# A change to a kernel

A Trainium2 kernel in raw Bass. Each change is traced through the code before it is run; then its result is given, and at the end why.

## The inputs

From the reference program:

~~~python
D_MODEL = 1024
BATCH = 1
SEQ = 256
DEPTH = 2
CHUNK = 64
N_META = 16
N_MIXERS = 2
EPS = 1e-6
GLA_HEADS = 4
GLA_KEY = D_MODEL // 2
GLA_DK = GLA_KEY // GLA_HEADS
GLA_DV = D_MODEL // GLA_HEADS
GLA_GATE_RANK = 16
GLA_TAU = 16.0
GLA_IN = 2 * GLA_KEY + 2 * D_MODEL
ATT_HEADS = 8
ATT_HEAD_DIM = D_MODEL // ATT_HEADS
KV_LATENT = 256
IDX_HEADS = 8
IDX_DIM = 64
TOPK_MAX = 256
Q_BLOCK = 128
DSA_IN = ATT_HEADS * ATT_HEAD_DIM + KV_LATENT + IDX_HEADS * IDX_DIM + IDX_DIM + IDX_HEADS
REL_BUCKETS = 32
REL_MAX_DIST = 128
D_FF = -(-(8 * D_MODEL) // (3 * 256)) * 256
N_GLA = (DEPTH + 1) // 2
N_DSA = DEPTH // 2
PAD = Q_BLOCK - N_META
N_A_LAYERS = DEPTH // 2
N_B_LAYERS = DEPTH - N_A_LAYERS
RMS_EPS = 1e-6
GN_EPS = 1e-5
ROPE_THETA = 10000.0
MASK_VALUE = -1e30
RET_HEADS = 4
RET_QK_DIM = D_MODEL // RET_HEADS
RET_V_DIM = 2 * D_MODEL // RET_HEADS
RET_IN = 2 * RET_HEADS * RET_QK_DIM + 2 * RET_HEADS * RET_V_DIM
MLA_HEADS = 8
MLA_NOPE = 128
MLA_ROPE = 64
def setup_inputs(seed=0):
    out = dict(first_inputs(seed))
    for name, value in second_inputs(seed + 1).items():
        if name != "x":
            out[name + "_2"] = value
    return out
def setup_inputs(seed=0):
    import zlib
    import numpy as np
    out = dict(_drawn_inputs(seed))
    spreads = {}
    factors = {'dsa_g_kv': 3.716,
     'norm_mix_g_2': 4.569,
     'norm_ffn_g_2': 4.986,
     'ret_gn_g_2': 8.0,
     'mla_norm_kv_g_2': 8.0,
     'mla_kv_a_norm_g_2': 8.0,
     'mla_q_a_norm_g_2': 8.0,
     'final_g_2': 2.783}
    for name, (base, spread) in spreads.items():
        noise = np.random.default_rng([zlib.crc32(name.encode()), seed]).standard_normal(out[name].shape)
        drawn = base * np.exp(spread * noise) if base else spread * noise
        out[name] = __import__('jax').numpy.asarray(drawn.astype(out[name].dtype))
    for name, factor in factors.items():
        out[name] = (out[name] * factor).astype(out[name].dtype)
    return out
~~~

## The kernel

This version passes the check below. Parts that the changes do not touch are left out, as marked.

~~~python
from contextlib import ExitStack
import numpy as np
import concourse.bass as bass
from concourse import mybir
F32 = mybir.dt.float32
F32R = mybir.dt.float32r
ALU = mybir.AluOpType
ACT = mybir.ActivationFunctionType
AX = mybir.AxisListType.X
P = 128
T = 272
NM = 16
TQ = 256
D = 1024
# ... lines 15 to 29 left out
OUT_OF_REACH = -2.0e38
TAKEN = -3.0e38
RKEY = (0, 128, 256)
RSIZE = (128, 128, 16)
NI = (272, 192, 64)
I0 = (0, 80, 208)
DOFF = (0, 272, 464)
DW = 528
C_ID, C_COSR, C_SINR, C_COSM, C_SINM, C_SCAN, C_END = 0, 128, 400, 672, 944, 1216, 1488
ROWS = [("norm_mix", 16), ("norm_ffn", 16), ("norm_final", 8), ("gla_g_out", 8), ("gla_b_a", 4),
        ("dsa_g_kv", 2), ("norm_mix_g_2", 16), ("norm_ffn_g_2", 16), ("ret_gn_g_2", 16),
        ("mla_norm_kv_g_2", 8), ("mla_kv_a_norm_g_2", 4), ("mla_q_a_norm_g_2", 6), ("final_g_2", 8)]
class Seen:
    def __init__(self, e):
        self.e, self.top = e, {}
    def wait_ge(self, sem, v):
        if v > self.top.get(sem.name, 0):
            self.top[sem.name] = v
            self.e.wait_ge(sem, v)
class Banks:
    def __init__(self, banks, s_full, sems):
        self.banks, self.s_full, self.sems = banks, s_full, sems
        self.at, self.by, self.value, self.filled = {}, [], [], {}
        self.count, self.next = dict.fromkeys(sems, 0), dict.fromkeys(sems, 0)
    def take(self, w, key, by, steps=1):
        n = len(self.by)
        if n >= 4:
            w.wait_ge(self.sems[self.by[n - 4]], self.value[n - 4])
        self.count[by] += steps
        self.at[key] = n
        self.by.append(by)
        self.value.append(self.count[by])
        return self.banks[n % 4]
    def bank(self, key):
# ... lines 64 to 76 stand in the diff
        self.pair, self.hi, self.lo = pair, pair[:, 0], pair[:, 1]
        self.s_hi, self.s_lo, self.base = s_hi, s_lo, base
def build(nc, A, out):
    ctx = ExitStack()
    with ctx:
        def sb(name, shape, dt=F32):
            return ctx.enter_context(nc.sbuf_tensor(name, shape, dt))
        def sem(name):
            return ctx.enter_context(nc.semaphore(name))
        h = sb("h", [P, KC, T])
        xx = sb("xx", [P, 2, KC, T], F32R)
        aa = sb("aa", [P, 2, FC, T], F32R)
        xh, xl, ah, al = xx[:, 0], xx[:, 1], aa[:, 0], aa[:, 1]
        raw = [sb(f"raw{i}", [P, 2048]) for i in range(NRAW)]
        uh = [sb(f"uh{i}", [P, 1024], F32R) for i in range(NFIRST)]
        ul = [sb(f"ul{i}", [P, 1024], F32R) for i in range(NUNIT)]
        cst = sb("cst", [P, C_END])
        gains = sb("gains", [P, P])
        ones = sb("ones", [P, P])
        small = sb("small", [P, 24])
        eps6, eps5, one, spare = (small[:, i:i + 1] for i in range(4))
        gx, token = small[:, 4:20], small[:, 20:23]
        rbc = sb("rbc", [P, T])
        rst = [sb(f"rst{i}", [P, T]) for i in range(2)]
        ssq = [sb(f"ssq{i}", [P, T]) for i in range(3)]
        sqt = sb("sqt", [P, 2, T])
        tmps = sb("tmp", [P, 6, T])
        tmp = [tmps[:, i, :] for i in range(6)]
        NAR = 13760
        arena = sb("arena", [P, NAR])
        psum = [ctx.enter_context(nc.psum_tensor(f"ps{i}", [P, 512], F32)) for i in range(8)]
        biasd = nc.dram_tensor("bias_rows", (8, NR * (LB + 1)), F32, kind="Internal").ap()
        ident = cst[:, C_ID:C_ID + P]
        gcol, off = {}, 0
        for name, n in ROWS:
            gcol[name] = off
            off += n
        def G(c):
            return gains[:, c:c + 1]
        class Arena:
            def __init__(self):
                self.at = 0
            def __call__(self, *shape):
                n = int(np.prod(shape))
                v = arena[:, self.at:self.at + n]
                self.at += n
                assert self.at <= NAR, self.at
                if len(shape) == 2:
                    v = v.rearrange("p (a b) -> p a b", a=shape[0])
                if len(shape) == 3:
                    v = v.rearrange("p (a b c) -> p a b c", a=shape[0], b=shape[1])
                return v
        ar = Arena()
        g_kf = ar(4, T)
        g_qf = ar(4, T)
        g_O = ar(KC, T)
        g_stage = arena[:, 0:3 * D].rearrange("p (a b) -> p a b", a=3)
        g_square = arena[:, ar.at:ar.at + D]
        g_diag = arena[:, ar.at + D:ar.at + D + 3 * P]
        g_S = [ar(5, 256) for _ in range(3)]
        grow = ar(P)
        g_et = ar(4, 5)
        g_kdt = ar(3, 512)
        g_vt = ar(3, D)
# ... lines 141 to 147 stand in the diff
        d_qi = Ef[:, 0:1024].rearrange("p (a b) -> p a b", a=4)
        d_kim = Ef[:, 1024:1024 + 2 * T].rearrange("p (a b) -> p a b", a=2)
        d_cf = Ef[:, 1568:1568 + 2 * T].rearrange("p (a b) -> p a b", a=2)
        d_E = [Ef[:, NE * j:NE * (j + 1)] for j in range(5)]
        d_KT = ar(KC, T)
        d_vt = ar(3, D)
        d_acc = ar(NE)
        d_relu = [tmps[:, 2 * j:2 * j + 2, :].rearrange("p a n -> p (a n)")[:, 0:NE] for j in range(3)]
        d_best = ar(2, 8)
        d_w8 = ar(2, 8)
        d_bias = ar(KC, NE)
        d_pt = [ar(5, P) for _ in range(2)]
        d_q = [ar(TQ) for _ in range(3)]
        d_stat = ar(4, 16)
        d_wT = d_pt[0].rearrange("p a b -> p (a b)")[:, 0:TQ]
        d_hot = d_KT[0:32, 0:2, :]
        d_brow = d_KT.rearrange("p a b -> p (a b)")[0:8, 2 * T:4 * T]
        d_rb = d_KT[0:32, 4, 0:8]
        ar = Arena()
        r_cs, r_sn = ar(T), ar(T)
        r_kq = ar(16, T)
        r_vt = ar(3, 2 * D)
        r_dk = [ar(DW) for _ in range(2)]
        r_sc = [ar(DW) for _ in range(2)]
        r_stage = r_vt[:, 0, 0:D]
        r_sqm = ar(NM)
        r_kept = [r_cs, r_sn]
        OC = [(2 * (v // 4) + v % 4) if v % 4 < 2 else (8 + 2 * (v // 4) + v % 4 - 2) for v in range(16)]
        ar = Arena()
        m_q = [ar(TQ) for _ in range(3)]
        m_qr = ar(4, TQ)
        m_KT = ar(KC, T)
        m_km = ar(2, T)
        m_vt = ar(3, D)
# ... lines 182 to 246 left out
        def qrope_slab(W, h0):
            def part(r, j):
                return r[:, j * 384:(j + 1) * 384].rearrange("p (k n) -> p k n", k=6)
            def unit(r, half):
                v = r[:, 0:1536].rearrange("p (a k n) -> p a k n", a=4, k=6)
                return v[:, :, :, 32 * half:32 * half + 32]
            slabs.append(([(lambda r, j=j: part(r, j),
                            W[:, (h0 + j) * 192 + 128:(h0 + j + 1) * 192].rearrange("(k p) n -> p k n", p=P))
                           for j in range(4)],
                          [(lambda r, half=half: unit(r, half), "heads") for half in range(2)]))
# ... lines 257 to 341 left out
        s_mm, s_ax = sem("s_mm"), sem("s_ax")
        s_dyl, s_myl, s_dout, s_mout = sem("s_dyl"), sem("s_myl"), sem("s_dout"), sem("s_mout")
        lin = Banks(psum[0:4], s_mm, {"D": sem("s_lin_dve"), "A": sem("s_lin_act"), "do": s_dout, "mo": s_mout})
        aux = Banks(psum[4:8], s_ax, {"D": sem("s_aux_dve"), "A": sem("s_aux_act"), "d": s_dyl, "m": s_myl})
# ... lines 346 to 390 left out
        def _(e):
# ... lines 392 to 418 left out
            def chunk(key, by, x, n0, n1, k0=0, part=None, pair=False):
                ps = lin.take(w, key, by)
                product(ps, x, n0, n1, k0, True, True, part, pair)
                lin.filled[key] = n_mm
            def together(keys, x, n0, n1, between=None, pair=False):
                banks = [lin.take(w, key, "D") for key in keys]
# ... lines 425 to 431 left out
            def wide(stage, x, n0, parts, side=0):
                if side:
                    together([(stage, "o", k) for k in range(side)], x, n0, T)
                for j in range(4):
                    k0 = 0
                    for p in range(parts):
                        n = unit_n(min(len(unit_end), NU - 1))
                        for c in range(2):
                            if 2 * j + c < side:
                                continue
                            key = (stage, "o", 2 * j + c)
                            ps = lin.take(w, key, "D") if p == 0 else lin.bank(key)
                            product(ps, x, n0, T, k0, p == 0, p == parts - 1, None, stage in PAIRED and j < 3)
                            lin.filled[key] = n_mm
                        k0 += n
            def rows(stage, x, ks):
                nonlocal n_mm
                u = len(unit_end)
                for j in range(KC):
                    if ks[0] == 0 and j % 2 == 0:
                        lin.take(w, (stage, "sum", j // 2), stage + "o", 2)
                    ps = lin.bank((stage, "sum", j // 2))[:, (j % 2) * TQ:(j % 2) * TQ + TQ]
                    for q, k in enumerate(ks):
                        hi, lo = unit_hi(u + q), unit_lo(u + q)
                        w.wait_ge(s_hi, u + q + 1)
                        w.wait_ge(s_lo, u + q + 1)
                        w.wait_ge(x.s_hi, k + 1)
                        w.wait_ge(x.s_lo, k + 1)
                        e.matmul(ps, hi[:, j, :], x.hi[:, k, NM:T], start=(k == 0 and j % 2 == 0), stop=False)
                        e.matmul(ps, hi[:, j, :], x.lo[:, k, NM:T], start=False, stop=False)
                        i = e.matmul(ps, lo[:, j, :], x.hi[:, k, NM:T], start=False,
                                     stop=(k == KC - 1 and j % 2 == 1))
                    if j == KC - 1 or (ks[-1] == KC - 1 and j % 2 == 1):
                        i.then_inc(s_mm, 1)
# ... lines 466 to 473 stand in the diff
                n_ax += 1
                aux.filled[key] = n_ax
            def total(key, by, s_sum, v, buf, n):
                ps = small(key, by)
                w.wait_ge(s_const, 4)
                w.wait_ge(s_sum, v)
                done(e.matmul(ps[:, 0:n], ones[:, :], buf[:, 0:n], start=True, stop=True), key)
            def to_tokens(key, src, s_src, v):
                ps = small(key, "A")
                w.wait_ge(s_src, v)
                e.transpose(ps[0:NM, 0:P], src[:, 0:NM], ident)
                for g in (1, 2):
                    i = e.transpose(ps[:, g * P:(g + 1) * P], src[:, WIN[g]:WIN[g] + P], ident)
                done(i, key)
            def ffn(f, n0, between):
                x = norm_x(2 * f + 1)
                def squared(v):
                    total(("n", 2 * f + 1), "A", s_ssq[2 * f + 1], v, ssq[0], T - n0)
                if f in PAIRED:
                    together([(f, "g", 0), (f, "g", 1)], x, n0, T, None, True)
                    squared(KC - 1)
                else:
                    together([(f, "g", 0), (f, "g", 1)], x, n0, T, lambda: squared(13))
                for j in range(FC // 2):
                    for c in range(4):
                        key = (f, "gu"[c // 2], 2 * j + c % 2)
                        if j or c >= 2:
                            chunk(key, "D", x, n0, T, 0, None, f in PAIRED)
                        between(4 * j + c)
                wide(f, ffn_y(f), n0, 3)
            w.wait_ge(s_const, 1)
            for _ in range(10):
                e.matmul(psum[3][:, 0:P], ones[:, :], ones[:, :], start=True, stop=True)
            ps = small("gain0", "D")
            w.wait_ge(s_id, 16)
            w.wait_ge(s_row0, 16)
            done(e.transpose(ps[:, 0:16], grow[0:16, :], ident[0:16, 0:16]), "gain0")
            for b, (s_in, v) in enumerate(((s_x[0], 16), (s_meta, 16), (s_x[1], 16))):
                w.wait_ge(s_in, v)
                if b == 1:
                    w.wait_ge(s_mz, 1)
                for k in range(KC):
                    ring = lin if k < 4 else aux
                    key = ("x", k)
                    ps = ring.take(w, key, "A" if k == 1 else "D") if b == 0 else ring.bank(key)
                    n = (1, 0, 2)[b]
                    i = e.transpose(ps[:, n * P:(n + 1) * P], g_stage[:, n, k * P:(k + 1) * P], ident)
                    if b == 2 and k < 4:
                        i.then_inc(s_mm, 1)
                        n_mm += 1
                        lin.filled[key] = n_mm
                    elif b == 2:
                        done(i, key)
            x = norm_x(0)
            def gate(c):
                key = ("z", c)
                ps = small(key, "D")
                w.wait_ge(s_a2, 16)
                w.wait_ge(*lin.emptied("a1"))
                done(e.matmul(ps[:, 0:T], g_a2[:, c * P:(c + 1) * P], g_ha, start=True, stop=True), key)
            def gla_v(c):
                to_tokens(("gv", c), tmp[c % 6], *lin.emptied(("gv", c)))
            def gla_k(c):
                to_tokens(("gk", c), g_kf[:, c, :], s_gkd, 1)
            def state(c):
                w.wait_ge(*aux.emptied(("gk", c)))
# ... lines 540 to 555 stand in the diff
            def gla_total(c):
                total(("gt", c), "A", s_gsq, 3 * c + 3, ssq[1 + c % 2], T)
            chunk("a1", "D", x, 0, T)
            chunk(("gk", 0), "D", x, 0, T)
            ps = small(("n", 0), "D")
            w.wait_ge(s_diag, 3)
            done(e.matmul(ps[:, 0:T], ones[:, :], g_diag[:, P - NM:3 * P], start=True, stop=True), ("n", 0))
            chunk(("gk", 1), "D", x, 0, T)
            ps = small("gain1", "D")
            w.wait_ge(s_row, 16 * (len(ROWS) - 1))
            done(e.transpose(ps[:, 0:P], grow[:, :], ident), "gain1")
            gate(0)
            gate(1)
            chunk(("gk", 2), "D", x, 0, T)
            gate(2)
            gate(3)
            chunk(("gk", 3), "D", x, 0, T)
            for c in range(4):
# ... lines 574 to 581 stand in the diff
                    gla_k(2 * s - 2)
                    gla_k(2 * s - 1)
                if 4 <= s < 12 and s % 2 == 0:
# ... lines 585 to 590 stand in the diff
                    a = t - 8
                    ps = small(("b", a), "A")
                    w.wait_ge(s_dhot, 32)
                    done(e.matmul(ps[0:8, 0:T], d_rb, d_hot[:, a, :], start=True, stop=True), ("b", a))
            ffn(0, 0, bias_rows)
            x = norm_x(2)
            def index_head(hd):
                c, m = hd // 2, hd % 2
                w.wait_ge(*lin.emptied(("di", c)))
                w.wait_ge(*lin.emptied("dki"))
                ps = small(("dI", hd), "A")
                for b in range(2):
                    i = e.matmul(ps[:, KEYS[b]], d_qi[:, c, b * P:(b + 1) * P], d_kim[:, m, 0:NKEY[b]], start=True,
                                 stop=True)
                done(i, ("dI", hd))
            def dsa_v(c):
                to_tokens(("dv", c), tmp[c % 6], *lin.emptied(("dv", c)))
            def dsa_logits(hd):
                w.wait_ge(*lin.emptied(("dq", hd)))
                ps = small(("dL", hd), "D")
                for b in range(2):
                    i = e.matmul(ps[:, KEYS[b]], d_q[hd % 3][:, b * P:(b + 1) * P], d_KT[:, hd, 0:NKEY[b]], start=True,
                                 stop=True)
                done(i, ("dL", hd))
            def weights_turned(stage, hd, E, s_p):
                Eb = [E[:, KEYS[b]] for b in range(2)]
                for b in range(2):
                    key = (stage + "P", hd, b)
                    ps = small(key, "AD"[b])
                    w.wait_ge(s_p, 2 * hd + b + 1)
                    for g in range(b + 2):
                        i = e.transpose(ps[:, g * P:(g + 1) * P], Eb[b][:, WIN[g]:WIN[g] + P], ident)
                    done(i, key)
            def attended(stage, hd, vt, pt):
                key = (stage + "V", hd)
                ps = small(key, stage)
# ... lines 627 to 633 left out
                done(i, key)
            together(["dki", ("dc", 0)], x, 0, T, lambda: total(("n", 2), "A", s_ssq[2], 13, ssq[0], T))
            chunk(("dc", 1), "D", x, 0, T)
            ps = small("dw8", "D")
# ... lines 638 to 640 left out
            done(i, "dw8")
# ... lines 642 to 672 left out
            def new_meta(t):
                if t >= 8 and t % 2 == 0 and t < 24:
                    k = (t - 8) // 2
                    ps = small(("meta", k), "A")
                    w.wait_ge(s_rstage, 16)
                    done(e.transpose(ps[:, 0:NM], r_stage[0:NM, k * P:(k + 1) * P], ident[0:NM, 0:NM]), ("meta", k))
            ffn(1, NM, new_meta)
            x = norm_x(4)
            def ret_v(c):
                ps = small(("rv", c), "A")
# ... lines 683 to 685 left out
                done(i, ("rv", c))
            def scores(hd, part):
                ps = small(("rS", hd, part), "D")
# ... lines 689 to 694 left out
                done(i, ("rS", hd, part))
            def ret_out(hd, v):
                c = 4 * hd + v
                ps = small(("rO", c), "A")
# ... lines 699 to 703 left out
                done(i, ("rO", c))
# ... lines 705 to 720 left out
            def both_totals():
                ps = small("both", "D")
                w.wait_ge(s_const, 4)
                w.wait_ge(s_both, 8)
                done(e.matmul(ps[:, 0:T], ones[:, :], ssq[1][:, :], start=True, stop=True), "both")
# ... lines 726 to 748 left out
            def mla_logits(hd):
# ... lines 750 to 754 left out
                ps = small(("mL", hd), "A")
# ... lines 756 to 760 left out
                done(i, ("mL", hd))
# ... lines 762 to 796 left out
            def turn(k):
                for b in range(2):
                    n = 2 * (k // 4) + b
                    key = ("res", n)
                    if n not in outs:
                        outs[n] = small(key, "AD"[n // 2])
                    w.wait_ge(s_hg, k + 1)
                    i = e.transpose(outs[n][:, (k % 4) * P:(k % 4) * P + P], e_hg[:, k, b * P:(b + 1) * P], ident)
                    if k % 4 == 3:
                        done(i, key)
# ... lines 807 to 814 left out
            for j in range(4):
                for p in range(3):
                    for c in range(2):
                        key = (3, "o", 2 * j + c)
                        ps = lin.take(w, key, "D") if p == 0 else lin.bank(key)
# ... lines 820 to 825 left out
            ps = lin.take(w, "fac", "A")
# ... lines 827 to 833 left out
        def _(e):
            w = Seen(e)
            u = 0
            def hi():
# ... lines 838 to 844 left out
                if u in PADS:
                    w.wait_ge(s_pad, 2 * PADS.index(u) + 2)
# ... lines 847 to 857 left out
            def table(function):
                e.activation(spare[:, 0:1], one[:, :], function)
            def wide(stage, parts, i, n0, g):
                table(ACT.Sqrt)
# ... lines 862 to 868 left out
            def rows_h(s_done, i, g):
                hi()
                table(ACT.Sqrt)
# ... lines 872 to 893 left out
            def ffn(f, n0, between):
                n = T - n0
                def silu(c):
                    if f in PAIRED:
                        w.wait_ge(s_gsum, FC * PAIRED.index(f) + c + 1)
# ... lines 899 to 902 left out
                    e.activation(tmp[(2 * c + 1) % 6][:, 0:n], tmp[2 * c % 6][:, 0:n], ACT.Silu).then_inc(s_silu, 1)
# ... lines 904 to 906 left out
                for j in range(FC // 2):
                    for t in range(4):
                        hi()
                        if j == 0 and t == 2:
                            root(("n", 2 * f + 1), float(D), eps6, rbc[:, n0:T])
                            table(ACT.Silu)
# ... lines 913 to 926 left out
            table(ACT.Sqrt)
# ... lines 928 to 959 left out
            table(ACT.Exp)
            hi()
            def gla_v(c):
                to_tokens(("gv", c), g_vt[:, :, c * P:(c + 1) * P], s_gv0, 1)
            def gla_k(c):
                to_tokens(("gk", c), g_kdt[:, :, c * P:(c + 1) * P], s_gv0, 1)
            def gla_read(c):
                for v in range(2):
                    key = ("gO", c, v)
                    w.wait_ge(*aux.full(key))
                    e.activation(g_O[:, 2 * c + v, :], aux.bank(key)[:, 0:T], ACT.Copy).then_inc(aux.empties(key, "A"), 1)
            def gla_y_hi(k):
                w.wait_ge(s_gmul, k + 1)
                e.activation(ah[:, k, :], g_O[:, k, :], ACT.Copy).then_inc(s_gyh, 1)
            hi()
            hi()
            hi()
            hi()
            hi()
            for c in range(4):
                hi()
                if c == 0:
                    w.wait_ge(*aux.emptied(("z", 3)))
                    e.activation(g_zb, g_za, ACT.Abs).then_inc(s_gact, 1)
                    w.wait_ge(s_gact, 1)
                    e.activation(g_zb, g_zb, ACT.Exp, scale=-1.0).then_inc(s_gact, 1)
                    w.wait_ge(s_gact, 2)
                    e.activation(g_zb, g_zb, ACT.Ln, bias=one[:, :]).then_inc(s_gact, 1)
                if c == 3:
                    w.wait_ge(s_gdve, 10)
                    e.activation(g_za, g_za, ACT.Exp, scale=-1.0 / 16).then_inc(s_gact, 1)
                    e.activation(g_et[:, :, 0:1], g_zb[:, :, NM - 1:NM], ACT.Exp, scale=1.0 / 16).then_inc(s_gact, 1)
                    e.activation(g_et[:, :, 1:5], g_zb[:, :, 79:T:64], ACT.Exp, scale=1.0 / 16).then_inc(s_gact, 1)
            def gla_silu(c):
                w.wait_ge(*lin.emptied(("gr", c)))
                if c >= 6:
                    w.wait_ge(s_gmul, c - 5)
# ... lines 997 to 1007 stand in the diff
                    gla_k(2 * s - 4)
# ... lines 1009 to 1018 stand in the diff
                if s == 13:
                    gla_y_hi(2)
                    gla_y_hi(3)
# ... lines 1022 to 1027 stand in the diff
            def bias_rows(t):
                if t == 5:
                    w.wait_ge(s_gyl, 8)
                    e.dma_start(d_hot, A["c_hot"].rearrange("b (a n) -> b a n", a=2)).then_inc(s_dhot, 16)
                    e.dma_start(d_rb, A["rel_bias"]).then_inc(s_dhot, 16)
                if t in (9, 10):
                    a = t - 9
                    key = ("b", a)
                    w.wait_ge(*aux.full(key))
                    e.activation(d_brow[:, a * T:a * T + T], aux.bank(key)[0:8, 0:T], ACT.Copy).then_inc(
                        aux.empties(key, "A"), 1)
                if t == 11:
                    w.wait_ge(*aux.emptied(("b", 1)))
                    e.dma_start(biasd.rearrange("h (r n) -> h r n", r=NR)[:, :, 0:LB],
                                d_brow.unsqueeze(1).broadcast_to([8, NR, LB])).then_inc(s_bd, 16)
            ffn(0, 0, bias_rows)
            wide(0, 3, 2, 0, lambda k: G(gcol["norm_mix"] + 8 + k))
            def index_head(hd):
                key = ("dI", hd)
                w.wait_ge(*aux.full(key))
                if hd >= 3:
                    w.wait_ge(s_acc, 2 * hd - 4)
                e.activation(d_relu[hd % 3], aux.bank(key)[:, 0:NE], ACT.Relu, scale=0.125).then_inc(
                    aux.empties(key, "A"), 1)
            def weights_turned(stage, hd, pt):
                key = (stage + "P", hd, 0)
                w.wait_ge(*aux.full(key))
                if hd >= 2:
                    w.wait_ge(*aux.full((stage + "V", hd - 2)))
                e.activation(pt[:, 0:2, :], aux.bank(key)[:, 0:2 * P].rearrange("p (a n) -> p a n", n=P), ACT.Copy).then_inc(
                    aux.empties(key, "A"), 1)
            def y_hi(stage, hd, signal):
                key = (stage + "V", hd)
                w.wait_ge(*aux.full(key))
                e.activation(ah[:, hd, NM:T], aux.bank(key)[:, 0:TQ], ACT.Copy).then_inc(signal, 1)
# ... lines 1063 to 1068 left out
            for c in range(4):
# ... lines 1070 to 1073 left out
                if c == 2:
                    root("dct", 256.0, eps6, rst[0][:, :])
                    table(ACT.Exp)
# ... lines 1077 to 1189 left out
            for c in range(16):
# ... lines 1191 to 1199 left out
                e.activation(r_kept[c % 2], tmp[1 + c % 3][:, :], ACT.Silu).then_inc(s_rsilu, 1)
# ... lines 1201 to 1224 left out
            for hd in range(8):
                hi()
                if hd == 4:
                    root("mqt", 768.0, eps6, rst[1][:, 0:TQ])
                    table(ACT.Exp)
# ... lines 1230 to 1275 left out
            table(ACT.Sqrt)
# ... lines 1277 to 1295 left out
        def _(e):
# ... lines 1297 to 1326 left out
                e.tensor_tensor(dst, lin.bank(key)[:, 0:T - n0], rbc[:, n0:T], ALU.mult).then_inc(lin.empties(key, "D"), 1)
# ... lines 1328 to 1331 left out
            def add_h(stage, k, n0):
                key = (stage, "o", k)
                w.wait_ge(*lin.full(key))
                if stage in PAIRED:
                    ps, t, at = lin.bank(key), tmp[4 + k % 2][:, 0:TQ], 14 * PAIRED.index(stage) + 2 * k
                    if k < 6:
                        e.tensor_reduce(t, ps.rearrange("p (a n) -> p n a", a=2), AX, ALU.add).then_inc(s_half, 1)
# ... lines 1339 to 1341 left out
                    else:
                        e.tensor_tensor(t, ps[:, 0:TQ], rbc[:, NM:T], ALU.mult).then_inc(s_half, 1)
                        w.wait_ge(s_half, 14 * PAIRED.index(stage) + k + 7)
                    e.tensor_tensor(h[:, k, NM:T], h[:, k, NM:T], t, ALU.add).then_inc(lin.empties(key, "D"), 1)
                    return
                e.tensor_tensor(h[:, k, n0:T], h[:, k, n0:T], lin.bank(key)[:, 0:T - n0], ALU.add).then_inc(
# ... lines 1348 to 1352 left out
            def rows_h(stage, s_done, i, g):
                lo()
                lo()
                for j in range(KC // 2):
                    w.wait_ge(*lin.full((stage, "sum", j)))
                    for k in (2 * j, 2 * j + 1):
                        half = lin.bank((stage, "sum", j))[:, (k % 2) * TQ:(k % 2) * TQ + TQ]
                        e.tensor_tensor(h[:, k, NM:T], h[:, k, NM:T], half, ALU.add).then_inc(s_done, 1)
# ... lines 1361 to 1385 left out
            def ffn(f, n0, between):
                n = T - n0
                def sums(key, t):
                    w.wait_ge(*lin.full(key))
                    e.tensor_reduce(t, lin.bank(key).rearrange("p (a n) -> p n a", a=2), AX, ALU.add).then_inc(
# ... lines 1391 to 1429 left out
            e.memset(ones[:, :], 1.0).then_inc(s_const, 1)
            e.memset(eps6[:, :], 1e-6).then_inc(s_const, 1)
            e.memset(eps5[:, :], 1e-5).then_inc(s_const, 1)
            e.memset(one[:, :], 1.0).then_inc(s_const, 1)
            w.wait_ge(*aux.full("gain0"))
            e.tensor_copy(gains[:, 0:16], aux.bank("gain0")[:, 0:16]).then_inc(aux.empties("gain0", "D"), 1)
            def h_first(k):
                ring = lin if k < 4 else aux
                w.wait_ge(*ring.full(("x", k)))
                e.tensor_copy(h[:, k, :], ring.bank(("x", k))[:, P - NM:3 * P]).then_inc(ring.empties(("x", k), "D"), 1)
            lo()
            h_first(0)
            for k in range(KC):
                ring = lin if k < 4 else aux
                src = ring.bank(("x", k))[:, P - NM:3 * P] if k else h[:, 0, :]
                w.wait_ge(s_xh[0], k + 1)
                e.scalar_tensor_tensor(xl[:, k, :], src, G(gcol["norm_mix"] + k), xh[:, k, :].bitcast(F32), ALU.mult,
                                       ALU.subtract).then_inc(s_xl[0], 1)
            lo()
            h_first(2)
            h_first(4)
            w.wait_ge(s_tr, 1)
            e.reciprocal(token, token).then_inc(s_tr, 1)
            w.wait_ge(s_tr, 2)
            for g in range(3):
                e.tensor_scalar(g_diag[:, g * P:(g + 1) * P], ident, token[:, g:g + 1], None, ALU.mult).then_inc(s_diag, 1)
            lo()
            for k in (3, 5, 6, 7):
                h_first(k)
            def gate(c):
                key = ("z", c)
                w.wait_ge(*aux.full(key))
                e.tensor_scalar(g_za[:, c, :], aux.bank(key)[:, 0:T], G(gcol["gla_b_a"] + c), None, ALU.add).then_inc(
                    aux.empties(key, "D"), 1)
# ... lines 1464 to 1481 stand in the diff
                e.reciprocal(r, r).then_inc(s_ginv, 1)
                w.wait_ge(s_ginv, c + 1)
                for v in range(2):
                    o = g_O[:, 2 * c + v, :]
                    e.tensor_tensor(o, o, r, ALU.mult).then_inc(s_gO, 1)
            def gla_merge(k):
                o = g_O[:, k, :]
                w.wait_ge(s_gO, k + 1)
                w.wait_ge(s_gsilu, k + 1)
                e.scalar_tensor_tensor(o, o, G(gcol["gla_g_out"] + k), g_kept[k % 6], ALU.mult, ALU.mult).then_inc(s_gmul, 1)
            lo()
            w.wait_ge(*aux.full(("n", 0)))
            e.tensor_copy(rbc[:, :], aux.bank(("n", 0))[:, 0:T]).then_inc(aux.empties(("n", 0), "D"), 1)
            w.wait_ge(*aux.emptied(("n", 0)))
            scaled("a1", g_ha)
            scaled(("gk", 0), g_kf[:, 0, :])
            lo()
            lo()
            w.wait_ge(*aux.full("gain1"))
            e.tensor_copy(gains[:, 16:P], aux.bank("gain1")[:, 16:P]).then_inc(aux.empties("gain1", "D"), 1)
            w.wait_ge(*aux.emptied("gain1"))
            f0, m0 = gcol["norm_final"], gcol["norm_mix_g_2"]
            e.tensor_tensor(gx[:, 0:KC], gains[:, f0:f0 + KC], gains[:, m0:m0 + KC], ALU.mult).then_inc(s_gx, 1)
            e.tensor_tensor(gx[:, KC:2 * KC], gains[:, f0:f0 + KC], gains[:, f0:f0 + KC], ALU.mult).then_inc(s_gx, 1)
            scaled(("gk", 1), g_kf[:, 1, :])
            lo()
            gate(0)
            gate(1)
            scaled(("gk", 2), g_kf[:, 2, :])
            lo()
            gate(2)
            gate(3)
            scaled(("gk", 3), g_kf[:, 3, :])
            for c in range(4):
                lo()
                if c == 1:
                    w.wait_ge(s_gact, 3)
                    e.scalar_tensor_tensor(g_za, g_za, 0.0, g_zb, ALU.min, ALU.subtract).then_inc(s_gdve, 1)
                    w.wait_ge(s_gdve, 1)
                    w.wait_ge(s_tab, 16)
                    for q in range(4):
                        e.tensor_tensor_scan(g_zb[:, q, :], cst[:, C_SCAN:C_SCAN + T], g_za[:, q, :], 0.0, ALU.mult,
                                             ALU.add).then_inc(s_gdve, 1)
                if c == 2:
                    w.wait_ge(s_gdve, 5)
                    e.tensor_tensor(g_za[:, :, 0:NM], g_zb[:, :, 0:NM], g_zb[:, :, NM - 1:NM].broadcast_to([P, 4, NM]),
                                    ALU.subtract).then_inc(s_gdve, 1)
                    for q in range(4):
                        zc = g_zb[:, q, NM:T].rearrange("p (c n) -> p c n", n=64)
                        e.tensor_tensor(g_za[:, q, NM:T].rearrange("p (c n) -> p c n", n=64), zc,
                                        zc[:, :, 63:64].broadcast_to([P, 4, 64]), ALU.subtract).then_inc(s_gdve, 1)
                key = ("gq", c)
                w.wait_ge(*lin.full(key))
                e.scalar_tensor_tensor(g_qf[:, c, :], lin.bank(key)[:, 0:T], 128.0 ** -0.5, rbc[:, :], ALU.mult,
                                       ALU.mult).then_inc(lin.empties(key, "D"), 1)
            for s in range(16):
                if 4 <= s < 12 and s % 2 == 0:
                    state((s - 4) // 2)
                lo()
                if s == 0:
# ... lines 1542 to 1551 stand in the diff
                if s == 15:
                    gla_merge(6)
                if 6 <= s < 14:
                    w.wait_ge(*aux.full(("gv", s - 6)))
                if s >= 14:
                    w.wait_ge(s_gsilu, s - 13)
                scaled(("gv", s) if s < 8 else ("gr", s - 8), tmp[s % 6][:, :])
            gla_merge(7)
            for k in (6, 7):
                w.wait_ge(s_gyl, k)
                w.wait_ge(s_gyh, k + 1)
                e.tensor_tensor(al[:, k, :], g_O[:, k, :], ah[:, k, :].bitcast(F32), ALU.subtract).then_inc(s_gyl, 1)
            wide("g", 1, 1, 0, 0, 0, lambda k: G(gcol["norm_ffn"] + k))
            ffn(0, 0, lambda t: None)
            wide(0, 3, 2, 0, 0, 0, lambda k: G(gcol["norm_mix"] + 8 + k))
            def index_head(hd):
                nonlocal n_acc
                w.wait_ge(*aux.emptied(("dI", hd)))
                for b in range(2):
                    t, acc = d_relu[hd % 3][:, KEYS[b]], d_acc[:, KEYS[b]]
                    if hd == 0:
                        w.wait_ge(*aux.emptied("dw8"))
                        e.tensor_scalar(acc, t, d_w8[:, b, 0:1], None, ALU.mult).then_inc(s_acc, 1)
                    else:
                        w.wait_ge(s_acc, n_acc - 1)
                        e.scalar_tensor_tensor(acc, t, d_w8[:, b, hd:hd + 1], acc, ALU.mult, ALU.add).then_inc(s_acc, 1)
                    n_acc += 1
            def best_eight(k):
                for b in range(2):
                    w.wait_ge(s_best, 4 * k + 1 + b)
                    e.max(d_best[:, b, :], d_acc[:, KEYS[b]]).then_inc(s_best, 1)
                for b in range(2):
                    cur = d_acc[:, KEYS[b]]
                    w.wait_ge(s_best, 4 * k + 3 + b)
# ... lines 1586 to 1648 left out
            for t in range(14):
# ... lines 1650 to 1666 left out
                if 0 <= hd < 8:
# ... lines 1668 to 1673 left out
                    e.tensor_tensor(E, aux.bank(key)[:, 0:NE], d_bias[:, hd, :], ALU.add).then_inc(aux.empties(key, "D"), 1)
# ... lines 1675 to 1689 left out
            def meta_square(t):
                if t >= 10 and t % 2 == 0 and t < 26:
# ... lines 1692 to 1696 left out
                    else:
                        e.tensor_tensor(r_sqm, m, m, ALU.mult).then_inc(s_metasq, 1)
                        w.wait_ge(s_metasq, 2 * k)
                        e.tensor_tensor(total, total, r_sqm, ALU.add).then_inc(s_metasq, 1)
# ... lines 1701 to 1705 left out
            def both(k):
# ... lines 1707 to 1710 left out
                else:
# ... lines 1712 to 1716 left out
                    e.scalar_tensor_tensor(total, sqt[:, k % 2, 0:TQ], g, total, ALU.mult, ALU.add).then_inc(s_both, 1)
# ... lines 1718 to 1724 left out
                e.tensor_tensor(tmp[last][:, 0:n], p1, s1, ALU.mult).then_inc(lin.empties(k1, "D"), 1)
                e.tensor_tensor(tmp[last + 1][:, 0:n], p2, c1, ALU.mult).then_inc(lin.empties(k2, "D"), 1)
# ... lines 1727 to 1766 left out
            for s in range(32):
# ... lines 1768 to 1770 left out
                if s == 1:
                    w.wait_ge(*aux.full(("n", 4)))
                    e.tensor_scalar(rq, aux.bank(("n", 4))[:, 0:TQ], EPS, D * EPS * EPS, ALU.mult, ALU.add).then_inc(s_jr, 1)
                    w.wait_ge(*aux.full("both"))
                    ps = aux.bank("both")
                    e.tensor_scalar(rbc[:, 0:NM], ps[:, 0:NM], D * EPS, None, ALU.add).then_inc(s_jr, 1)
                    w.wait_ge(s_jr, 1)
                    e.tensor_tensor(rq, rq, ps[:, NM:T], ALU.add).then_inc(aux.empties("both", "D"), 1)
# ... lines 1779 to 1843 left out
            for m in range(2):
                for n, op in ((0, ALU.subtract), (2, ALU.add)):
# ... lines 1846 to 1945 left out
        def _(e):
# ... lines 1947 to 1952 left out
            def squares(i, stage, n0, between=None):
                total = ssq[0][:, 0:T - n0]
                w.wait_ge(*aux.full(("n", i - 1)))
                for k in range(KC):
# ... lines 1957 to 1970 left out
                    if k:
                        e.tensor_tensor(total, total, sq, ALU.add).then_inc(s_ssq[i], 1)
            def sum_squares(i):
                total = ssq[0][:, 0:TQ]
                for k in range(1, KC):
                    w.wait_ge(s_sq[i], k + 1)
                    w.wait_ge(s_ssq[i], k - 1)
                    e.tensor_tensor(total, total, sqt[:, k % 2, 0:TQ], ALU.add).then_inc(s_ssq[i], 1)
# ... lines 1979 to 1981 left out
            e.memset(g_vt[:, 0, :], 0.0).then_inc(s_gv0, 1)
# ... lines 1983 to 1985 left out
            for c in range(4):
# ... lines 1987 to 1994 left out
                e.tensor_tensor(total, total, sq, ALU.add).then_inc(s_gsq, 1)
# ... lines 1996 to 2008 left out
            e.tensor_tensor(total, total, sqt[:, 0, :], ALU.add).then_inc(s_dcs, 1)
            w.wait_ge(s_bias, 16 * 2 * (P // NR))
            w.wait_ge(s_mask, 1)
            def hide(hd):
                e.tensor_tensor(d_bias[:, hd, :], d_bias[:, hd, :], d_acc, ALU.add).then_inc(s_bm, 1)
# ... lines 2014 to 2028 left out
            def ret_rope(hd, a):
# ... lines 2030 to 2033 left out
                e.tensor_tensor(r_kq[:, 2 * c + 1, :], tmp[2][:, :], tmp[3][:, :], ALU.add).then_inc(s_rrope, 1)
            def ret_sum(hd):
# ... lines 2036 to 2039 left out
                e.tensor_tensor(total, o[0], o[1], ALU.add).then_inc(s_rsum, 1)
                for v in (2, 3):
                    w.wait_ge(*aux.emptied(("rO", 4 * hd + v)))
                    w.wait_ge(s_rsum, 3 * hd + v - 1)
                    e.tensor_tensor(total, total, o[v], ALU.add).then_inc(s_rsum, 1)
            def ret_squares(hd):
# ... lines 2046 to 2048 left out
                for v in range(4):
# ... lines 2050 to 2052 left out
                    if v:
                        w.wait_ge(s_rsq, 7 * hd + 2 * v)
                        e.tensor_tensor(total, total, sq, ALU.add).then_inc(s_rsq, 1)
# ... lines 2056 to 2077 left out
            def low_rank_squares(total, src, key, first, s_sum, n):
                for k, c in enumerate(first):
# ... lines 2080 to 2082 left out
                    if k:
                        w.wait_ge(s_sum, 2 * k)
                        e.tensor_tensor(total, total, sq, ALU.add).then_inc(s_sum, 1)
# ... lines 2086 to 2088 left out
            def q_rope(a):
                w.wait_ge(*lin.emptied(("mr", a, 1)))
                for g in range(4):
# ... lines 2092 to 2094 left out
                    e.tensor_tensor(m_qr[to, 2 * a + g // 2, :], tmp[2 + 2 * a][rows_, 0:TQ], tmp[3 + 2 * a][rows_, 0:TQ],
                                    ALU.add).then_inc(s_qs, 1)
# ... lines 2097 to 2110 left out
        def _(e):
# ... lines 2112 to 2132 left out
            for b in range(2):
                for half in range(2):
                    n = 2 * half + b
                    w.wait_ge(*aux.emptied(("res", n)))
                    e.dma_start(out[0, b * P:(b + 1) * P, half * 512:(half + 1) * 512], e_res[:, n, :]).then_inc(s_out, 16)
# ... lines 2138 to 2192 left out
~~~

## The check

Each version is built for the chip and then run in the instruction-level simulator with its race detector on. The run must end, and the outputs must be finite and agree with the reference within bounds. A version can fail by a data race, a semaphore race, a deadlock, NaN or inf, wrong values, a read of memory that it has not written, or a refusal by the build. The simulator fills memory that was never written with NaN and refuses most reads of bytes that still belong to an earlier tile.

## Change 1, to the kernel above

~~~diff
--- before.py
+++ after.py
@@ -64,13 +64,13 @@
         return self.banks[self.at[key] % 4]
     def full(self, key):
         return self.s_full, self.filled[key]
-    def emptied(self, key):
+    def emptied(self, key, left=0):
         n = self.at[key]
-        return self.sems[self.by[n]], self.value[n]
-    def empties(self, key, by):
+        return self.sems[self.by[n]], self.value[n] - left
+    def empties(self, key, by, left=0):
         n = self.at[key]
         self.next[by] += 1
-        assert self.by[n] == by and self.value[n] == self.next[by], key
+        assert self.by[n] == by and self.value[n] == self.next[by] + left, key
         return self.sems[by]
 class Split:
     def __init__(self, pair, s_hi, s_lo, base=0):
@@ -141,7 +141,7 @@
         g_a2, g_ha = g_kdt[:, 0, :], g_kdt[:, 1, 0:T]
         g_kept = [g_kf[:, c, :] for c in range(4)] + [ar(T) for _ in range(2)]
         g_za, g_zb = g_O[:, 0:4, :], g_O[:, 4:8, :]
-        SEG = ((0, 0, NM), (1, 0, 64), (1, 64, 128), (2, 0, 64), (2, 64, 128))
+        SEG = ((0, 0, 64), (1, 0, 64), (1, 64, 128), (2, 0, 64), (2, 64, 128))
         ar = Arena()
         NE = sum(NKEY)
         Ef = ar(2176)
@@ -466,8 +466,8 @@
                         n_mm += 1
                         lin.filled[(stage, "sum", j // 2)] = n_mm
                 unit_end.extend([n_mm] * len(ks))
-            def small(key, by):
-                return aux.take(w, key, by)
+            def small(key, by, steps=1):
+                return aux.take(w, key, by, steps)
             def done(i, key):
                 nonlocal n_ax
                 i.then_inc(s_ax, 1)
@@ -540,16 +540,20 @@
                 w.wait_ge(*aux.emptied(("gv", 2 * c + 1)))
                 for g in range(5):
                     q, a, b = SEG[g]
-                    ps = small(("gS", c, g), "D")
-                    done(e.matmul(ps[:, 0:256], g_kdt[a:b, q, c * P:(c + 1) * P], g_vt[a:b, q, 256 * c:256 * c + 256],
-                                  start=True, stop=True), ("gS", c, g))
+                    key = ("gS", c, g // 2)
+                    if g % 2 == 0:
+                        ps = small(key, "D", 2 if g < 4 else 1)
+                    i = e.matmul(ps[:, 256 * (g % 2):256 * (g % 2) + 256], g_kdt[a:b, q, c * P:(c + 1) * P],
+                                 g_vt[a:b, q, 256 * c:256 * c + 256], start=True, stop=True)
+                    if g % 2 or g == 4:
+                        done(i, key)
             def read_state(c):
                 w.wait_ge(*lin.emptied(("gq", c)))
                 for v in range(2):
                     ps = small(("gO", c, v), "A")
                     for g in range(5):
                         n0, n1 = (0, NM) if g == 0 else (NM + 64 * (g - 1), NM + 64 * g)
-                        w.wait_ge(*aux.emptied(("gS", c, g)))
+                        w.wait_ge(*aux.emptied(("gS", c, g // 2)))
                         i = e.matmul(ps[:, n0:n1], g_S[c % 3][:, g, v * P:(v + 1) * P], g_qf[:, c, n0:n1],
                                      start=True, stop=True)
                     done(i, ("gO", c, v))
@@ -574,8 +578,8 @@
                 chunk(("gq", c), "D", x, 0, T)
             for s in range(16):
                 chunk(("gv", s) if s < 8 else ("gr", s - 8), "D", x, 0, T)
-                if 6 <= s < 14 and s % 2 == 0:
-                    gla_total((s - 6) // 2)
+                if s in (6, 8):
+                    gla_total(s // 2 - 3)
                 if 1 <= s < 9:
                     gla_v(s - 1)
                 if s in (1, 2):
@@ -585,6 +589,8 @@
                     read_state((s - 4) // 2)
                 if 3 <= s < 11 and s % 2 == 1:
                     state((s - 3) // 2)
+                if s in (9, 11):
+                    gla_total((s - 5) // 2)
             wide("g", y_gla, 0, 1, 3)
             def bias_rows(t):
                 if t in (8, 9):
@@ -997,11 +1003,13 @@
                 e.activation(g_kept[c % 6], tmp[(8 + c) % 6][:, :], ACT.Silu).then_inc(s_gsilu, 1)
             for s in range(16):
                 hi()
-                if 7 <= s < 15 and s % 2 == 1:
-                    c = (s - 7) // 2
+                if s in (7, 9, 10, 12):
+                    c = (7, 9, 10, 12).index(s)
                     if c >= 2:
                         w.wait_ge(s_gO, 2 * c - 2)
                     root(("gt", c), 256.0, eps6, rst[c % 2][:, :])
+                    if c >= 2:
+                        table(ACT.Silu)
                 if 2 <= s < 10:
                     gla_v(s - 2)
                 if s in (2, 3):
@@ -1009,10 +1017,6 @@
                     gla_k(2 * s - 3)
                 if 5 <= s < 13 and s % 2 == 1:
                     gla_read((s - 5) // 2)
-                if s == 9:
-                    gla_silu(0)
-                if s >= 9:
-                    gla_silu(s - 8)
                 if s == 11:
                     gla_y_hi(0)
                     gla_y_hi(1)
@@ -1022,6 +1026,10 @@
                 if s == 15:
                     gla_y_hi(4)
                     gla_y_hi(5)
+                if s == 9:
+                    gla_silu(0)
+                if s >= 9:
+                    gla_silu(s - 8)
             gla_y_hi(6)
             gla_y_hi(7)
             wide("g", 1, 1, 0, lambda k: G(gcol["norm_ffn"] + k))
@@ -1464,18 +1472,18 @@
             def state(c):
                 S = g_S[c % 3]
                 for g in range(5):
-                    key = ("gS", c, g)
+                    key, left = ("gS", c, g // 2), int(g in (0, 2))
                     w.wait_ge(*aux.full(key))
-                    ps = aux.bank(key)
+                    ps = aux.bank(key)[:, 256 * (g % 2):256 * (g % 2) + 256]
                     if g == 0:
                         if c == 3:
                             w.wait_ge(*aux.full(("gO", 0, 1)))
-                        e.tensor_copy(S[:, 0, :], ps[:, 0:256]).then_inc(aux.empties(key, "D"), 1)
+                        e.tensor_copy(S[:, 0, :], ps).then_inc(aux.empties(key, "D", left), 1)
                     else:
                         w.wait_ge(s_gact, 6)
-                        w.wait_ge(*aux.emptied(("gS", c, g - 1)))
-                        e.scalar_tensor_tensor(S[:, g, :], S[:, g - 1, :], g_et[:, c, g:g + 1], ps[:, 0:256], ALU.mult,
-                                               ALU.add).then_inc(aux.empties(key, "D"), 1)
+                        w.wait_ge(*aux.emptied(("gS", c, (g - 1) // 2), int(g - 1 in (0, 2))))
+                        e.scalar_tensor_tensor(S[:, g, :], S[:, g - 1, :], g_et[:, c, g:g + 1], ps, ALU.mult,
+                                               ALU.add).then_inc(aux.empties(key, "D", left), 1)
             def gla_normed(c):
                 w.wait_ge(*aux.emptied(("gt", c)))
                 r = rst[c % 2][:, :]
@@ -1542,10 +1550,8 @@
                     w.wait_ge(s_gact, 4)
                     w.wait_ge(*lin.emptied(("gk", 3)))
                     e.tensor_tensor(g_kf, g_kf, g_za, ALU.mult).then_inc(s_gkd, 1)
-                if s in (9, 11, 13):
-                    gla_normed((s - 9) // 2)
-                if s == 14:
-                    gla_normed(3)
+                if s in (7, 9, 11, 13):
+                    gla_normed((s - 7) // 2)
                 if 10 <= s < 15 and s % 2 == 0:
                     gla_merge(s - 10)
                     gla_merge(s - 9)
~~~

### Trace

1. Hunks in order.
   - `emptied`/`empties` gain `left`, an offset on a ring value.
   - `SEG[0]` becomes `(0, 0, 64)`: rows 0:64 of `g_kdt[:,0]` and `g_vt[:,0]`.
   - `small` gains `steps`.
   - PE `state` packs five 256-column products into three aux banks. `read_state` waits on `g // 2`.
   - PE `gla_total` is issued at s = 6, 8, 9, 11 (was 6, 8, 10, 12).
   - ACT `root` runs at s = 7, 9, 10, 12, with `table(ACT.Silu)` for c >= 2. `gla_silu` moves after the `gla_y_hi` calls.
   - DVE `state` reads bank halves with `left`. `gla_normed` runs at s = 7, 9, 11, 13.

2. Ring accounting. `small(key, "D", 2 if g < 4 else 1)` adds 2, 2, 1 to the D count. Take a base count of N.
   - The values are N+2 (key 0), N+4 (key 1), N+5 (key 2).
   - DVE `empties`: g=0 has next N+1, left 1, so N+2 matches. g=1 gives N+2. g=2 has N+3 with left 1, so N+4. g=3 gives N+4. g=4 gives N+5.
   - Nothing else takes a D bank of `aux` between these keys, because gv, gk, gO and gt are all "A". The assertion holds.

3. DVE chain waits. `aux.emptied(("gS", c, (g - 1) // 2), int(g - 1 in (0, 2)))` gives N+1 for g=1, N+2 for g=2, N+3 for g=3 and N+4 for g=4. Each is the completion of the previous segment. Only DVE raises this semaphore, so no other increment can meet these waits.

4. Bank reuse. `take` waits on `self.value[n - 4]`, the full value, so a paired bank is not refilled after only its first half is read. `read_state` also waits on full pair values: g=0 waits N+2, which is later than strictly needed, and g=4 waits N+5.

5. Are the widened operand rows written?
   - Rows 16:64 of `g_vt[:, 0]` come from `e.memset(g_vt[:, 0, :], 0.0)`, signalled on `s_gv0`. ACT's `gla_v` passes `s_gv0, 1` to `to_tokens`, and PE waits on `gv` emptied by ACT.
   - Rows 16:64 of `g_kdt[:, 0]` are `g_a2`, whose full 128 partitions the gate matmul already reads after `w.wait_ge(s_a2, 16)`. They must therefore be written and finite.
   - The ACT copy body of `to_tokens` is left out. PE writes only `ps[0:NM, 0:P]` for window 0, so 16 rows is what there is to copy.
   - A finite key row times a zero value row adds 0, and the sum for segment 0 is unchanged.

6. Arena overlap: `g_kf`, `g_qf` and `g_O` end at 4352, `g_S` at 8192, `grow` at 8320, `g_et` at 8340, `g_kdt` at 9876 and `g_vt` at 12948. `g_square` and `g_diag` reach 5760 and do not touch `g_vt`.

7. Two `start=True` matmuls in one bank. The Trainium skill's PSUM page says `first_mm` clears bits over the bank, not data. Columns 0:256 keep their result when 256:512 is written, and nothing accumulates later. One `done` on the second matmul suffices, since MATMULs complete in program order. DVE reads only after that, so PE and DVE do not meet in the bank.

8. Row tiles. Pair 0 uses rows 0:64 twice. Pair 1 is g=2 with rows 64:128 and g=3 with rows 0:64, both into one bank at different columns. Can they be in flight together? The TensorE page says differing row groups run concurrently, and the PSUM page says different row tiles may not access one bank at the same time, with a collision at 4 columns or more. No wait stands between the two matmuls, so this is a real hazard on the chip. Their order of completion is fixed and their bytes are disjoint, so values in an ordered model stay right. Whether the race detector models row-tile concurrency within PE is not shown by any printed line. This remains the open risk.

9. Aux order on PE by s:
   - s=5: v4, S1 ×3.
   - s=6: T0, v5, O1 ×2.
   - s=7: v6, S2 ×3.
   - s=8: T1, v7, O2 ×2.
   - s=9: S3 ×3, T2.
   - s=10: O3 ×2.
   - s=11: T3.

10. Deadlock check of those takes.
   - T0 needs v4 emptied (ACT s=6) and `s_gsq` 3 from `gla_read(0)` (ACT s=5).
   - v6 needs T0's root (ACT s=7, right after `hi`).
   - S2.1 needs O1.0 (ACT s=7).
   - T1 needs v6 (ACT s=8).
   - S3.0 needs T1's root (ACT s=9), S3.1 needs v7 and S3.2 needs O2.0, all at ACT s=9 after that root.
   - T2 needs O2.1 and `s_gsq` 9, both following from `gla_read(2)` at ACT s=9.
   - O3.0 needs S3.0 emptied (DVE s=10, before its `lo`), which needs only PE s=9.
   - T3 needs S3.2 emptied, and `s_gsq` 12 from `gla_read(3)` at ACT s=11.
   No cycle appears. Pool's own waits in that loop are left out.

11. ACT and DVE. At ACT s=9, `root(("gt", 1))` precedes `gla_silu(1)`, which waits on `gr` 1 emptied at DVE s=9. DVE s=9 first runs `gla_normed(1)`, which waits on that root, already issued.
   - ACT s=10 root 2 waits `s_gO >= 2`, from DVE s=7. ACT s=12 root 3 waits 4, from DVE s=9. These also cover the reuse of `rst[0]` and `rst[1]`.
   - DVE normed 2 at s=11 follows ACT s=10, and normed 3 at s=13 follows ACT s=12.

12. Silu moved behind `gla_y_hi`.
   - ACT s=11 waits `s_gmul` 2, from DVE s=10 merges 0 and 1, which need `s_gsilu` 2 (ACT s=9).
   - ACT s=13 waits 4, from DVE s=12, needing silu 3 (ACT s=11).
   - ACT s=15 waits 6, from DVE s=14, needing silu 5 (ACT s=13) and `s_gO` 6 (DVE s=11).
   - DVE s=15 `gla_merge(6)` needs silu 6 (ACT s=14) and `s_gO` 7 (s=13). Silu 7 comes after `scaled` of gr 7. No loop.

13. Buffers under the moves. `gla_silu(6)` rewrites `g_kept[0]` behind `s_gmul` 1, and `tmp[s % 6]` at s=14 waits `s_gsilu` 1. `gla_normed` rewrites `g_O` only after the gt chain, which follows Pool's squares. `ssq[1 + c % 2]` reuse for c >= 2 is guarded, if at all, in left-out Pool lines.

14. `g_S` reuse: c=3 writes slot 0 after `aux.full(("gO", 0, 1))`, and that wait is kept. The added `table(ACT.Silu)` calls write only `spare` on ACT's own queue.

15. Weighing. Counts, waits, values and issue order all close. The one fault found is the g=2/g=3 row-tile pair in one bank, which would be a PSUM conflict if the detector models it. PE results complete in order and the columns are disjoint, so a detector that orders PE accesses by queue would accept it. The riskiest new access otherwise is rows 16:64 of window 0, closed by `e.memset(g_vt[:, 0, :], 0.0)`. The forecast is a narrow pass, with a data race as the alternative.

Verdict before the run: it passes the check (chance of passing: 60 in 100).

### Result

The version failed with a data race.

~~~text
PsumBankConflict: PSUM bank conflict (core 0): PE WRITE(ps7) and the earlier PE WRITE(ps7) both use PSUM bank 7, partitions 0-31, and nothing orders them: the earlier instruction is PE instruction #377 and engine PE is only synchronized with PE instructions through #344. PSUM collision: two Tensor Engine matmuls from different row tiles (stationary operands at SBUF partitions 64 and 0, tiling mode 64x128) write the same PSUM bank quadrant (partitions 0-127 and 0-127) without ordering. The PE array runs different row tiles of one tiling mode concurrently; on trn2 this is NRT error 1004 (PSUM_COLLISION) at 4 or more fp32 columns per matmul and silently wrong sums at 1-2 columns.
Prior Instruction I-510 :  PE Matmult wait:S[s_aux_act]>=5 out=[dt.float32@ps7_set:[[512, 128], [1, 256]]] in=[dt.float32@arena_set+891540:[[13760, 64], [1, 256]], dt.float32@arena_set+889492:[[13760, 64], [1, 128]]] start_tensor_calc=True stop_tensor_calc=True tile_size=(64, 128) tile_position=(64, 0) 
Current Instruction I-511 :  PE Matmult out=[dt.float32@ps7_set+256:[[512, 128], [1, 256]]] in=[dt.float32@arena_set+11924:[[13760, 64], [1, 256]], dt.float32@arena_set+9364:[[13760, 64], [1, 128]]] start_tensor_calc=True stop_tensor_calc=True tile_size=(64, 128) tile_position=(0, 0)  update:S[s_ax]++1
~~~

## Trying a fix

Step 8 found it: I-510 is g=2 at tile_position (64, 0), I-511 is g=3 at (0, 0), both writing ps7. PE is synchronized only through #344, below #377. The repair needs g=2's completion awaited before g=3; the shared bank can then stay.

~~~diff
--- before.py
+++ after.py
@@ -546,6 +546,8 @@
                     i = e.matmul(ps[:, 256 * (g % 2):256 * (g % 2) + 256], g_kdt[a:b, q, c * P:(c + 1) * P],
                                  g_vt[a:b, q, 256 * c:256 * c + 256], start=True, stop=True)
-                    if g % 2 or g == 4:
+                    if g:
                         done(i, key)
+                    if g == 2:
+                        w.wait_ge(*aux.full(key))
             def read_state(c):
                 w.wait_ge(*lin.emptied(("gq", c)))
~~~

The increment on g=2 fires at its completion, and PE waits for that count before g=3, so the row tiles are ordered. The second `done` overwrites `aux.filled[key]`, so DVE still waits for both halves. Pairs 0 and 2 never mix row tiles. The extra `s_ax` count would hurt only a literal count in left-out lines, which is unlikely. Moved Pool and ACT work could still hide a race; a pass is the likelier outcome. Chance of passing: 77 in 100.

The patched version passed the check.

The run confirms that PE's wait on its own `s_ax` count orders g=2 before g=3, and the check reports no second fault. The patch cures the fault: both halves still share a bank, and g=3 and whatever PE issues after it now start only once g=2 has completed. A bank of its own for g=3 would also separate them. "Moved Pool and ACT work" in the try is wrong about Pool: the change moves work of PE, ACT and DVE and edits no line of Pool. The patched version was not run on a chip.

## Why change 1 failed

The deciding rule is in the message and on the Trainium skill's PSUM page: different row tiles of one tiling mode may not write the same bank quadrant unordered, disjoint columns included. The earlier kernel took a bank of the ring for each segment through `ps = small(("gS", c, g), "D")`, so segments 2 and 3 of one `c` lay in neighbouring banks, and a bank was taken again only behind the wait in `take`. The hazard is one of the chip, not only of the detector.

The trace in hindsight. Step 8 found the exact pair, "g=2 with rows 64:128 and g=3 with rows 0:64, both into one bank", and then left it open because no printed line showed that the detector models it. Step 15 turned that into a pass: "a detector that orders PE accesses by queue would accept it". That acceptance was assumed. The two pages cited in step 8 already made the pairing a collision on the chip, and the result shows that the check reports it.

Step 8 also leaned on "Their order of completion is fixed and their bytes are disjoint". Completion in program order does not keep two matmuls from overlapping, and the conflict is by bank and quadrant, not by byte. `SEG` and `g // 2` showed the hazard before the run.

Step 7 is right about the flags, the single `done` and the DVE read, but for a bank with two matmuls those points are enough only for segments 0 and 1, which share a row tile.

The ring arithmetic of steps 2 and 3 and the order of step 9 recount correctly.

When a change packs several partial-row matmuls into one quadrant of a PSUM bank, compare the start partitions of their stationary operands: two different row tiles of one tiling mode need separate banks, separate quadrants, or an ordering wait or an explicit drain between them, even for disjoint columns and in-order completion.
